# A change to a kernel

A Trainium2 kernel in raw Bass for eight cores. Each change is traced through the code before it is run; then its result is given, and at the end why.

## The inputs

From the reference program:

~~~python
D_MODEL = 1024
BATCH = 1
SEQ = 1024
DEPTH = 1
N_HEADS = 16
HEAD_DIM = 64
MIX_WIDTH = N_HEADS * HEAD_DIM
N_MIXERS = 2
SB_Q_BLOCK = 128
MOBA_BLOCK = 256
MOBA_TOPK = 3
MOBA_Q_CHUNK = 32
REL_BUCKETS = 32
REL_MAX_DIST = 128
LN_EPS = 1e-5
DEEPNORM_ALPHA = (2.0 * DEPTH) ** 0.25
DEEPNORM_BETA = (8.0 * DEPTH) ** -0.25
NEG_INF = -1e30
kernel_name = "hybrid_stickbreak_moba_deepnorm"
_drawn_inputs = setup_inputs
def setup_inputs(seed: int = 0) -> dict:
    key = jax.random.key(seed)
    kx, kin, kout, kg, kb, kr = jax.random.split(key, 6)
    x = jax.random.normal(kx, (BATCH, SEQ, D_MODEL), jnp.float32)
    w_in = jax.random.normal(kin, (DEPTH, D_MODEL, 4 * MIX_WIDTH), jnp.float32) * D_MODEL ** -0.5
    w_out = (jax.random.normal(kout, (DEPTH, MIX_WIDTH, D_MODEL), jnp.float32)
             * MIX_WIDTH ** -0.5 * DEEPNORM_BETA)
    ln_g = 1.0 + 0.02 * jax.random.normal(kg, (DEPTH, D_MODEL), jnp.float32)
    ln_b = 0.02 * jax.random.normal(kb, (DEPTH, D_MODEL), jnp.float32)
    rel_table = 0.2 * jax.random.normal(kr, (REL_BUCKETS, N_HEADS), jnp.float32)
    return {"x": x, "w_in": w_in, "w_out": w_out, "ln_g": ln_g, "ln_b": ln_b,
            "rel_table": rel_table}
def setup_inputs(seed=0):
    import zlib
    import numpy as np
    out = dict(_drawn_inputs(seed))
    spreads = {}
    factors = {}
    for name, (base, spread) in spreads.items():
        noise = np.random.default_rng([zlib.crc32(name.encode()), seed]).standard_normal(out[name].shape)
        drawn = base * np.exp(spread * noise) if base else spread * noise
        out[name] = __import__('jax').numpy.asarray(drawn.astype(out[name].dtype))
    for name, factor in factors.items():
        out[name] = (out[name] * factor).astype(out[name].dtype)
    return out
~~~

## The kernel

This version passes the check below. Parts that the changes do not touch are left out, as marked.

~~~python
from contextlib import ExitStack
import concourse.bass as bass
from concourse import mybir
F32 = mybir.dt.float32
F32R = mybir.dt.float32r
BF16 = mybir.dt.bfloat16
ALU = mybir.AluOpType
ACT = mybir.ActivationFunctionType
CORES = 8
P = 128
SEQ = 1024
DM = 1024
HEAD = 64
PAIRS = DM // (2 * HEAD)
KT = DM // P
ROWS = SEQ // CORES
LATE = ROWS // 2
HALF = SEQ // 2
QH = HALF // P
SCALE = float(HEAD) ** -0.5
ALPHA = 2.0 ** 0.25
EPS = 1e-5
QG_, K_, V_, WO_, RES_ = range(5)
FIRST = 2
V_PAIRS = 4
GROUPS = PAIRS // V_PAIRS
V_COLS = V_PAIRS * P
W_COLS = (slice(0, 2 * DM), slice(2 * DM, 3 * DM), slice(3 * DM, 3 * DM + KT * V_COLS))
W_SIZE = W_COLS[V_].stop
UNITS = tuple(tuple(slice(a, a + DM) for a in range(whole.start, whole.stop, DM)) for whole in W_COLS)
PIECE_STARTS = (0, 2, 4)
PIECES = tuple(slice(a * P, b * P) for a, b in zip(PIECE_STARTS, (*PIECE_STARTS[1:], KT)))
PIECE_AFTER = {1: 1, 3: 2}
FIRST_ORDER = ((0, 0), (1, 0), (0, 1), (1, 1), (0, 2), (1, 2), (0, 3), (1, 3), (0, 4), (0, 5), (1, 4), (0, 6), (1, 5),
               (0, 7), (1, 6), (1, 7))
HALVES = (0, 1)
SAME_WEIGHTS = (0, 2, 1)
PROJ = (0, 1)
ZB = (2, 3)
GB = 4
TB = (5, 6)
OB = 7
YB = PROJ
X_BUFS = 4
WARM_UP = 36
CHUNKS = 3
K_AFTER_TILES = {2: (0, 6), 5: (1, 2), 6: (1, 6)}
TILES_AFTER_K = {(0, 2): 0, (1, 0): 4, (1, 4): 5}
FIRST_TILES = 2
RAWS = 2
EARLY_RAWS = 3
SILUS = 3
OUT_ORDER = tuple(range(PAIRS))
STORES = (slice(0, HALF), slice(HALF, 3 * DM // 4), slice(3 * DM // 4, DM))
def schedule():
    def split(n, part):
        return [("split_w", n, (part, u)) for u in range(len(UNITS[part]))]
    def turn(p, *chunks):
        return [(step, p, i) for i in chunks for step in ("turn_w", "turn_read")]
    def tile(g, kt):
        return [("v", g, kt), ("v_read", g, kt)]
    first_v = split(0, V_)
    steps = [("first", 0, 0), *first_v[:3], ("k_read", 0, 0), ("k_read", 0, 1), first_v[3], ("own", 0, 0),
             *split(0, QG_), *split(2, K_)]
    steps += [("v_both", 0, 0), ("v_read", 0, 0), ("v_read", 0, 1), ("qg", 0, 0), ("qg", 0, 1), *split(1, QG_), ("v", 0, 2), ("turn_qg", 0, 0),
              ("v_read", 0, 2), *tile(0, 3), ("z", 0, 0), ("z", 0, 1), ("v", 0, 4), ("k_read", 1, 0),
              ("v_read", 0, 4), ("z", 0, 2), ("k_read", 1, 1), ("qg", 1, 0), ("qg", 1, 1), *turn(0, 0), ("v", 0, 5),
              *split(2, QG_), ("v_read", 0, 5), *turn(0, 1), ("turn_qg", 1, 0), *turn(0, 2), *tile(0, 6), ("z", 1, 0), ("z", 1, 1), *tile(0, 7), ("z", 1, 2)]
    steps += [("k", 2, (0, 0)), ("qg", 2, 0), ("qg", 2, 1), *split(3, QG_), *values(0), ("gate", 0, 0),
              ("k", 2, (0, 1)), ("k_read", 2, 0), ("turn_qg", 2, 0), *turn(1, 0), ("k", 2, (1, 0)), *turn(1, 1, 2),
              ("split_w", 1, (V_, 0)), ("k", 2, (1, 1)), ("k_read", 2, 1), *values(1), ("gate", 1, 0), *split(3, K_),
              ("z", 2, 0)]
    for p in range(3, V_PAIRS + 1):
        o = p - 1
        steps += [("qg", p, 0), ("z", o, 1), ("qg", p, 1), ("z", o, 2), *split(p + 1, QG_), ("k", p, (0, 0)),
                  *[("split_w", 1, (V_, 2))] * (p == 4), ("k", p, (0, 1)), ("k_read", p, 0), *turn(o, 0), ("turn_qg", p, 0), ("k", p, (1, 0)), *turn(o, 1, 2),
                  ("split_w", 1, (V_, 1 if p == 3 else 3)), ("k", p, (1, 1)), ("k_read", p, 1), *values(o),
                  ("gate", o, 0), *split(p + 1, K_), ("z", p, 0)]
    steps += [("v", 1, 0), ("z", 4, 1), ("z", 4, 2), ("v_read", 1, 0), *tile(1, 1), ("qg", 5, 0), ("qg", 5, 1),
              *split(6, QG_), *tile(1, 2), *turn(4, 0, 1), *tile(1, 3), *turn(4, 2), ("turn_qg", 5, 0), ("k", 5, (0, 0)),
              ("k", 5, (0, 1)), ("k_read", 5, 0), ("k", 5, (1, 0)), ("k", 5, (1, 1)), ("k_read", 5, 1), *split(6, K_),
              *tile(1, 4), ("z", 5, 0), *tile(1, 5), ("z", 5, 1), ("z", 5, 2), ("qg", 6, 0), ("qg", 6, 1),
              *split(7, QG_), *tile(1, 6), ("turn_qg", 6, 0), *tile(1, 7)]
    steps += [("k", 6, (0, 0)), ("split_wo", 0, 0), *values(4), ("gate", 4, 0), ("k", 6, (0, 1)), ("k_read", 6, 0),
              *turn(5, 0), ("split_wo", 1, 0), ("k", 6, (1, 0)), *turn(5, 1, 2), ("split_wo", 2, 0), ("k", 6, (1, 1)),
              ("k_read", 6, 1), *values(5), ("gate", 5, 0), *split(7, K_), ("z", 6, 0)]
    steps += [("qg", 7, 0), ("z", 6, 1), ("qg", 7, 1), ("z", 6, 2), ("split_wo", 3, 0), ("k", 7, (0, 0)),
              ("k", 7, (0, 1)), ("k_read", 7, 0), *turn(6, 0), ("turn_qg", 7, 0), ("split_wo", 4, 0), ("k", 7, (1, 0)),
              *turn(6, 1, 2), ("z", 7, 0), ("k", 7, (1, 1)), ("split_wo", 5, 0), ("k_read", 7, 1), ("res", 0, 0)]
    steps += [("values", 6, 0), ("values", 6, 1), ("out", 0, 0), ("out", 1, 0), ("z", 7, 1), ("z", 7, 2), ("o_read", 6, 0),
              ("o_read", 6, 1), ("gate", 6, 0), ("out", 0, 1), ("out", 1, 1), ("out", 2, 0), ("out", 2, 1), *turn(7, 0, 1),
              ("out", 3, 0), ("out", 3, 1), *turn(7, 2), ("split_wo", 6, 0), ("out", 4, 0), ("out", 4, 1),
              ("split_wo", 7, 0), *values(7), ("gate", 7, 0), ("out", 5, 0), ("out", 5, 1), ("residual", 0, 0),
              ("out", 6, 0), ("out", 6, 1), ("out", 7, 0), ("out", 7, 1)]
    return steps
def values(p):
    return [("values", p, 0), ("values", p, 1), ("o_read", p, 0), ("o_read", p, 1)]
STEPS = schedule()
RING = [(K_, 0, 0), (V_, 0, 0)] + [
    {"split_wo": (WO_, n, 0), "res": (RES_, 0, 0), "split_w": (i and i[0], n, i and i[1])}[step] for step, n, i in STEPS
    if step in ("split_wo", "res") or step == "split_w" and n]
RING_AT = {item: at for at, item in enumerate(RING)}
EARLY_RING = RING_AT[WO_, 0, 0]
RING_SLOT = [at % (EARLY_RAWS if at < EARLY_RING else RAWS) for at in range(len(RING))]
RING_BEFORE = [max((n for n in range(at) if RING_SLOT[n] == RING_SLOT[at]), default=None) for at in range(len(RING))]
RING_LOADS = [sum(RING_SLOT[n] == RING_SLOT[at] for n in range(1, at + 1)) for at in range(len(RING))]
LAST_THIRD = max(at for at in range(len(RING)) if RING_SLOT[at] == RAWS)
def stick_breaking_rows(nc, xT, xT_own, x_own, w_qg, w_k, w_v, w_out, ln_g, ln_b, identity, first_key, out):
    with ExitStack() as ctx:
        starts = {}
        def sb(name, shape, dt=F32):
            starts[name] = -(-nc.sbuf_base // 32) * 32
            return ctx.enter_context(nc.sbuf_tensor(name, shape, dt))
        def over(name, home, column, shape):
            return nc.alloc_sbuf_tensor_at(name, shape, F32, offset=starts[home] + 4 * column)
        def sem(name):
            return ctx.enter_context(nc.semaphore(name))
        ps = ctx.enter_context(nc.psum_tensor("ps", [P, 8, HALF], F32))
# ... lines 119 to 123 left out
        w_hi = sb("w_hi", [P, W_SIZE], F32R)
        w_lo = sb("w_lo", [P, W_SIZE], F32R)
        k_hi = sb("k_hi", [P, HALF], F32R)
        k_lo = sb("k_lo", [P, HALF], F32R)
        k_both = sb("k_both", [P, 2, HALF], F32R)
        q_diag = sb("q_diag", [P, 2, P], F32R)
        q_own = sb("q_own", [P, 2, 2, P], F32R)
        qg = sb("qg", [P, 2 * P])
        g_sig = sb("g_sig", [P, ROWS])
        silu = sb("silu", [P, SILUS, ROWS])
        vv = sb("vv", [P, KT, 2 * V_PAIRS, 2 * HEAD], F32R)
        keep = sb("keep", [P, CHUNKS, 1 + HALF])
# ... lines 136 to 142 left out
        ident = sb("ident", [P, P])
# ... lines 144 to 163 left out
        early_loaded = {key: sem(f"early_loaded_{('qg', 'k', 'v')[key[0]]}{key[1]}") for key in early_raw}
# ... lines 165 to 169 left out
        w_hi_done = [sem(f"w_hi_done_{n}") for n in ("qg", "k", "v")]
        w_split = [sem(f"w_split_{n}") for n in ("qg", "k", "v")]
# ... lines 172 to 174 left out
        v_done = sem("v_done")
        qg_done = sem("qg_done")
        qg_copied = sem("qg_copied")
        qg_turned = sem("qg_turned")
        q_hi_done = sem("q_hi_done")
        qg_split = sem("qg_split")
        k_hi_done = sem("k_hi_done")
        k_split = sem("k_split")
        v_hi_done = sem("v_hi_done")
        v_split = sem("v_split")
# ... lines 185 to 189 left out
        turned = sem("turned")
# ... lines 191 to 196 left out
        gated_parts = sem("gated_parts")
# ... lines 198 to 207 left out
        stored = sem("stored")
        def k_parts(p, h):
            return CHUNKS * p + (1, CHUNKS)[h]
        def hi_count(part, n, u):
            return len(UNITS[part]) * n + u + 1 if part != K_ else n + 1 + FIRST * (len(PIECES) - 1)
        def wait_split(engine, part, n, u):
            if part == WO_:
                engine.wait_ge(wo_split, WO_ORDER.index(n) + 1)
            elif part == RES_:
                engine.wait_ge(res_split, 1)
            elif part == K_ and n < FIRST:
                engine.wait_ge(piece_split, FIRST * (len(PIECES) - 1) + n + 1)
            else:
                engine.wait_ge(w_split[part], n - FIRST + 1 if part == K_ else len(UNITS[part]) * n + u + 1)
        def wo_parts(e):
            if e == 7:
                return [halves(t[:, 0, :]) for t in (x_hi, x_lo)]
            cols = (*UNITS[V_], *UNITS[QG_], *UNITS[K_])[e]
            return [halves(t[:, cols]) for t in (w_hi, w_lo)]
        def raw_of(part, n, u):
            if n == 0 and (part, u) in early_raw:
                return early_raw[part, u]
            slot = RING_SLOT[RING_AT[part, n, u]]
            return w_raw[:, slot, :] if slot < RAWS else third_raw[:, :]
        def halves(ap):
            return ap.rearrange("p (h c) -> p h c", h=2)
        def raw_sem(part, n, u):
            if n == 0 and (part, u) in early_raw:
                return early_loaded[part, u]
            return raw_loaded[RING_SLOT[RING_AT[part, n, u]]]
        def wait_raw(engine, part, n, u):
            if n == 0 and (part, u) in early_raw:
                engine.wait_ge(early_loaded[part, u], 16)
            else:
                at = RING_AT[part, n, u]
                engine.wait_ge(raw_loaded[RING_SLOT[at]], 16 * RING_LOADS[at])
        def v_bank(g, kt):
            return (PROJ if g or kt >= FIRST_TILES else ZB)[kt % 2]
        def turned_parts(i):
            tile, slot = ((wt0, 0), (wt1, 0), (wt1, 2))[i]
            return tile[:, :, slot, :], tile[:, :, slot + 1, :]
        def turn_bank(p, i):
            return TB[(CHUNKS * p + i) % 2]
        def value_tiles(j):
            return vv[:, j, :, 0:HEAD], vv[:, j, :, HEAD:2 * HEAD]
        def o_cols(head):
            return slice(2 * ROWS * head, 2 * ROWS * (head + 1))
        def mine(head):
            return slice(head * HEAD, (head + 1) * HEAD)
        def gated_hi(p):
            return gated_pair[:, p, 0, :]
        def gated_lo(p):
            return gated_pair[:, p, 1, :]
# ... lines 261 to 280 left out
            def load_piece(p, n):
                raw = k1_raw if p else raw_of(K_, 0, 0)
                sp.dma_start(raw[:, PIECES[n]], w_k[p, :, PIECES[n]]).then_inc(piece_loaded[p][n], 16)
# ... lines 284 to 325 left out
        def _(pe):
            def project_k(w_tiles, h, k, product, bank, last_product):
                w = w_tiles[product % 2][:, k * P:(k + 1) * P]
                x = (x_hi, x_hi, x_lo)[product][:, k, h * HALF:(h + 1) * HALF]
                last = k == KT - 1 and product == last_product
                mm = nc.tensor.matmul(ps[:, bank, :], w, x, start=(k == 0 and product == 0), stop=last)
                if last:
                    mm.then_inc(k_done, 1)
# ... lines 334 to 346 left out
            def keys(p, h, piece):
                if piece == 0:
                    wait_split(pe, K_, p, 0)
                    if p in K_AFTER_TILES:
                        g, kt = K_AFTER_TILES[p]
                        pe.wait_ge(v_split, KT * g + kt + h + 1)
                    else:
                        pe.wait_ge(k_split, k_parts(p - 1, h))
                for k in range(piece * KT // 2, (piece + 1) * KT // 2):
                    for product in SAME_WEIGHTS:
                        project_k((w_hi[:, W_COLS[K_]], w_lo[:, W_COLS[K_]]), h, k, product, PROJ[h], SAME_WEIGHTS[-1])
            def project_v(g, kt):
                if (g, kt - kt % 2) in TILES_AFTER_K:
                    pe.wait_ge(k_split, k_parts(TILES_AFTER_K[g, kt - kt % 2], kt % 2))
                else:
                    pe.wait_ge(v_split, KT * g + kt - 1)
                for k in range(KT):
                    if kt == 0 and k % 2 == 0:
                        wait_split(pe, V_, g, k // 2)
                    start = W_COLS[V_].start + k * V_COLS
                    for product in range(3):
                        x = (x_hi, x_hi, x_lo)[product][:, k, kt * P:(kt + 1) * P]
                        w = (w_hi, w_lo, w_hi)[product][:, start:start + V_COLS]
                        mm = nc.tensor.matmul(ps[:, PROJ[kt % 2], :], x, w, start=(k == 0 and product == 0),
                                              stop=(k == KT - 1 and product == 2))
                mm.then_inc(v_done, 1)
            def project_first_v():
                for k in range(KT):
                    if k % 2 == 0:
                        wait_split(pe, V_, 0, k // 2)
                    start = W_COLS[V_].start + k * V_COLS
                    for kt in range(FIRST_TILES):
                        for product in range(3):
                            x = (x_hi, x_hi, x_lo)[product][:, k, kt * P:(kt + 1) * P]
                            w = (w_hi, w_lo, w_hi)[product][:, start:start + V_COLS]
                            last = k == KT - 1 and product == 2
                            mm = nc.tensor.matmul(ps[:, ZB[kt], :], x, w, start=(k == 0 and product == 0), stop=last)
                            if last:
                                mm.then_inc(v_done, 1)
            def project_qg(p, piece):
                if piece == 0:
                    if p == 0:
                        pe.wait_ge(x_lo_done, KT + 2)
                    else:
                        pe.wait_ge(qg_copied, p)
                        pe.wait_ge(qg_split, p)
                wait_split(pe, QG_, p, piece)
                for k in range(piece * KT // 2, (piece + 1) * KT // 2):
                    for product in range(3):
                        x = (own_hi, own_hi, own_lo)[product][:, k, :]
                        w = (w_hi, w_lo, w_hi)[product][:, 2 * k * P:2 * (k + 1) * P]
                        last = k == KT - 1 and product == 2
                        mm = nc.tensor.matmul(ps[:, GB, 0:2 * P], x, w, start=(k == 0 and product == 0), stop=last)
                if piece == 1:
                    mm.then_inc(qg_done, 1)
            def turn_qg(p):
                if p == 0:
                    pe.wait_ge(consts_loaded, 32)
                else:
                    pe.wait_ge(qg_split, p)
                pe.wait_ge(qg_copied, p + 1)
                for i in range(2):
                    mm = nc.tensor.transpose(ps[:, GB, (2 + i) * P:(3 + i) * P], qg[:, i * P:(i + 1) * P], ident[:, :])
                mm.then_inc(qg_turned, 1)
            def scores(p, c):
                n = CHUNKS * p + c
                if c == 0:
                    pe.wait_ge(qg_split, p + 1)
                pe.wait_ge(k_split, n + 1)
                if n >= len(ZB):
                    pe.wait_ge(sigmoids_done, n - len(ZB) + 1)
                else:
                    pe.wait_ge(v_split, n + 1)
                products = 3 if c == 0 else 2
                for product in range(products):
                    if c == 0:
                        q = q_diag[:, (0, 0, 1)[product], :]
                        k = (k_hi, k_lo, k_hi)[product][:, :]
                    else:
                        q = q_own[:, c - 1, product, :]
                        k = k_both[:, c - 1, :]
                    mm = nc.tensor.matmul(ps[:, ZB[n % 2], :], q, k, start=(product == 0),
                                          stop=(product == products - 1))
                mm.then_inc(z_done, 1)
            def turn(p, i):
                n = CHUNKS * p + i
                pe.wait_ge(w_ready, n + 1)
                if n >= 2:
                    pe.wait_ge(turned_split, n - 1)
                else:
                    pe.wait_ge(k_split, k_parts(1, n))
                for t in range(QH):
                    mm = nc.tensor.transpose(ps[:, turn_bank(p, i), t * P:(t + 1) * P], take[:, i, t * P:(t + 1) * P],
                                             ident[:, :])
                mm.then_inc(turned, 1)
            def values(p, head):
                pe.wait_ge(turned_split, CHUNKS * p + 2 + head)
                if head == 0:
                    pe.wait_ge(v_split, KT * (p // V_PAIRS + 1))
                    if p:
                        pe.wait_ge(o_summed, 2 * p)
                cols = o_cols(head)
                whole = ps[:, OB, cols].rearrange("p (b s q) -> p b s q", b=2, s=2)
                for n, kt in enumerate([*range(QH, KT), *range(QH)]):
                    if kt >= QH:
                        o, w = ps[:, OB, cols], wt1[:, kt - QH, 2 * head:2 * head + 2, :]
                    else:
                        o, w = whole[:, :, 0, :], wt0[:, kt, :, mine(head)]
                    mm = nc.tensor.matmul(o, vv[:, kt, p % V_PAIRS * 2 + head, :], w, start=(n == 0), stop=(n == KT - 1))
                mm.then_inc(o_done, 1)
# ... lines 457 to 478 left out
            for step, p, i in STEPS:
# ... lines 480 to 483 left out
                elif step == "k":
                    keys(p, *i)
                elif step == "v":
                    project_v(p, i)
                elif step == "v_both":
                    project_first_v()
                elif step == "turn_qg":
# ... lines 491 to 502 left out
        def _(act):
            def copy(dst, src):
                return nc.scalar.activation(dst, src, ACT.Copy)
            def x_high(n):
                act.wait_ge(x_loaded[n % X_BUFS], 16 * (n // X_BUFS + (1 if n % X_BUFS else 0)))
                dst = x_hi[:, n, :] if n < KT else own_hi[:, :, :].rearrange("p k q -> p (k q)")
                copy(dst, x_raw[:, n % X_BUFS, :]).then_inc(x_hi_done, 1)
            def piece_high(p, n):
                act.wait_ge(piece_loaded[p][n], 16)
                raw, hi = (k1_raw, k1_hi) if p else (raw_of(K_, 0, 0), w_hi[:, W_COLS[K_]])
                copy(hi[:, PIECES[n]], raw[:, PIECES[n]]).then_inc(w_hi_done[K_], 1)
            def w_high(n, part, u):
                wait_raw(act, part, n, u)
                if part == QG_ and n:
                    act.wait_ge(qg_done, n)
                elif part == K_:
                    act.wait_ge(k_done, 2 * (n if n > FIRST else 1))
                elif part == V_ and n:
                    act.wait_ge(v_done, KT * n)
                copy(w_hi[:, UNITS[part][u]], raw_of(part, n, u)).then_inc(w_hi_done[part], 1)
            def k_high(p, h):
                act.wait_ge(k_done, 2 * p + h + 1)
                if p:
                    act.wait_ge(z_done, CHUNKS * p if h else CHUNKS * (p - 1) + 1)
                bank = (TB if p == 1 else PROJ)[h]
                if h == 0:
                    copy(k_hi[:, :], ps[:, bank, :]).then_inc(k_hi_done, 1)
                else:
                    for head in range(2):
                        copy(k_both[mine(head), head, :], ps[mine(head), bank, :]).then_inc(k_hi_done, 1)
            def v_high(g, j):
                act.wait_ge(v_done, KT * g + j + 1)
                if j == 0:
                    if g:
                        act.wait_ge(o_done, 2 * V_PAIRS * g)
                    else:
                        act.wait_ge(k_done, 2 * FIRST)
                src = ps[:, v_bank(g, j), :].rearrange("p (n d) -> p n d", d=HEAD)
                copy(value_tiles(j)[0], src).then_inc(v_hi_done, 1)
            def copy_qg(p):
                act.wait_ge(qg_done, p + 1)
                if p:
                    act.wait_ge(qg_turned, p)
                copy(qg[:, :], ps[:, GB, 0:2 * P]).then_inc(qg_copied, 1)
            def q_high(p):
                if p:
                    act.wait_ge(z_done, CHUNKS * p)
                    act.wait_ge(qg_split, p)
                else:
                    act.wait_ge(cleared, 2)
                act.wait_ge(qg_turned, p + 1)
                for head in range(2):
                    src = ps[mine(head), GB, 2 * P:3 * P]
                    copy(q_diag[mine(head), 0, mine(head)], src[:, 0:LATE])
                    copy(q_own[mine(head), head, 0, :], src)
                    copy(q_own[mine(1 - head), head, 0, :], src)
                nc.scalar.activation(g_sig[:, :], ps[:, GB, 3 * P:4 * P], ACT.Sigmoid).then_inc(q_hi_done, 1)
            def sigmoids(p, c):
                n = CHUNKS * p + c
                act.wait_ge(z_done, n + 1)
                if p and c == 0:
                    act.wait_ge(turned, CHUNKS * p)
                z = ps[:, ZB[n % 2], :]
                nc.scalar.activation(keep[:, c, 1:], z, ACT.Sigmoid, scale=-SCALE)
                nc.scalar.activation(take[:, c, :], z, ACT.Sigmoid, scale=SCALE).then_inc(sigmoids_done, 1)
            def turned_high(p, i):
                act.wait_ge(turned, CHUNKS * p + i + 1)
                if p and i == 0:
                    act.wait_ge(o_done, 2 * p)
                src = ps[:, turn_bank(p, i), :].rearrange("p (t q) -> p t q", t=QH)
                copy(turned_parts(i)[0], src).then_inc(turned_hi_done, 1)
            def move_o(p, head):
# ... lines 575 to 578 left out
                src = ps[other, OB, o_cols(head)].rearrange("p (b q) -> p b q", b=2)
                copy(osum[mine(head), :, :], src).then_inc(o_moved, 1)
            def wo_high(e):
                wait_raw(act, WO_, e, 0)
                if e < 4:
                    act.wait_ge(v_done, KT * GROUPS)
                elif e < 6:
                    act.wait_ge(qg_done, PAIRS)
                else:
                    act.wait_ge(k_done, 2 * PAIRS)
                copy(wo_parts(e)[0], halves(raw_of(WO_, e, 0))).then_inc(wo_hi_done, 1)
            act.wait_ge(cleared, 1)
            nc.scalar.activation(g_sig[:, 0:1], keep[:, 0, 0:1], ACT.Sigmoid)
            piece_high(0, 0)
            for h in HALVES:
                cols = slice(h * HALF, (h + 1) * HALF)
                act.wait_ge(x0_loaded[h], 16)
                copy(x_hi[:, 0, cols], x_raw[:, 0, cols]).then_inc(x_hi_done, 1)
            piece_high(1, 0)
            for n in range(1, KT):
# ... lines 599 to 602 left out
            for step, p, i in STEPS:
# ... lines 604 to 609 left out
                elif step == "res":
                    wait_raw(act, RES_, 0, 0)
                    act.wait_ge(consts_loaded, 32)
                    act.wait_ge(qg_done, PAIRS)
                    copy(ident_r[:, :], ident[:, :])
                    nc.scalar.activation(res_hi, raw_of(RES_, 0, 0), ACT.Copy, scale=ALPHA).then_inc(res_hi_done, 1)
                elif step == "qg" and i == 1:
                    copy_qg(p)
                elif step == "k_read":
                    k_high(p, i)
                elif step == "v_read":
                    v_high(p, i)
                elif step == "turn_qg":
                    q_high(p)
                elif step == "z":
                    sigmoids(p, i)
# ... lines 626 to 632 left out
        def _(dve):
            def x_low(n):
                dve.wait_ge(x_hi_done, n + 2)
                hi, lo = (x_hi[:, n, :], x_lo[:, n, :]) if n < KT else (
                    t[:, :, :].rearrange("p k q -> p (k q)") for t in (own_hi, own_lo))
                nc.vector.tensor_tensor(lo, x_raw[:, n % X_BUFS, :], hi.bitcast(F32),
                                        ALU.subtract).then_inc(x_lo_done, 1)
            def w_low(n, part, u):
                dve.wait_ge(w_hi_done[part], hi_count(part, n, u))
                cols = UNITS[part][u]
                nc.vector.tensor_tensor(w_lo[:, cols], raw_of(part, n, u), w_hi[:, cols].bitcast(F32),
                                        ALU.subtract).then_inc(w_split[part], 1)
            def k_low(p, h):
                bank = (TB if p == 1 else PROJ)[h]
                if h == 0:
                    dve.wait_ge(k_hi_done, CHUNKS * p + 1)
                    nc.vector.tensor_tensor(k_lo[:, :], ps[:, bank, :], k_hi[:, :].bitcast(F32),
                                            ALU.subtract).then_inc(k_split, 1)
                else:
                    for head in range(2):
                        dve.wait_ge(k_hi_done, CHUNKS * p + head + 2)
                        hi, lo = k_both[mine(head), head, :], k_both[mine(1 - head), head, :]
                        nc.vector.tensor_tensor(lo, ps[mine(head), bank, :], hi.bitcast(F32),
                                                ALU.subtract).then_inc(k_split, 1)
            def q_low(p):
                dve.wait_ge(q_hi_done, p + 1)
                if p >= SILUS:
                    dve.wait_ge(gated_parts, 2 * (p - SILUS + 1))
                for head in range(2):
                    src, hi = ps[mine(head), GB, 2 * P:3 * P], q_own[mine(head), head, 0, :].bitcast(F32)
                    nc.vector.tensor_tensor(q_diag[mine(head), 1, mine(head)], src[:, 0:LATE], hi[:, 0:LATE],
                                            ALU.subtract)
                    nc.vector.tensor_tensor(q_own[mine(head), head, 1, :], src, hi, ALU.subtract)
                nc.vector.tensor_tensor(silu[:, p % SILUS, :], ps[:, GB, 3 * P:4 * P], g_sig[:, :],
                                        ALU.mult).then_inc(qg_split, 1)
            def weights(p, c):
                n = CHUNKS * p + c
                dve.wait_ge(sigmoids_done, n + 1)
                if n == 0:
                    dve.wait_ge(consts_loaded, 32)
                if c:
                    dve.wait_ge(carried, 2 * (p + 1))
                kept, at = keep[:, c, 0:HALF], first[:, 1 + HALF:]
                if c == 0:
                    kept, at = keep[:, 0, :], first[:, 0:1 + HALF]
                nc.vector.tensor_tensor_scan(kept, kept, at, 1.0 if c else 0.0, ALU.mult, ALU.max).then_inc(scanned, 1)
                dve.wait_ge(scanned, n + 1)
                if c == 0:
                    for head in range(2):
                        nc.vector.tensor_copy(keep[0:LATE, 1 + head, 0:1],
                                              keep[mine(head), 0, HALF:]).then_inc(carried, 1)
                nc.vector.tensor_tensor(take[:, c, :], take[:, c, :], keep[:, c, 0:HALF], ALU.mult).then_inc(w_ready, 1)
# ... lines 685 to 714 left out
            for step, p, i in STEPS:
# ... lines 716 to 724 left out
                    x_low(KT)
                elif step == "k_read":
                    k_low(p, i)
                elif step == "turn_qg":
                    q_low(p)
                elif step == "z":
                    weights(p, i)
# ... lines 732 to 782 left out
WO_ORDER = [p for step, p, _ in STEPS if step == "split_wo"]
def kernel(x, w_in, w_out, ln_g, ln_b, rel_table):
# ... lines 785 to 790 left out
    q, k, v, g = (w_in[0].reshape(KT, P, 4, PAIRS, P)[:, :, n].transpose(2, 1, 0, 3) for n in range(4))
    shared = {
        "xT": rows.T.reshape(KT, P, SEQ),
        "w_qg": np.concatenate([q, g], axis=3).reshape(PAIRS, P, 2 * DM),
        "w_k": k.reshape(PAIRS, P, DM),
        "w_v": v.reshape(GROUPS, V_PAIRS, P, KT, P).transpose(0, 2, 3, 1, 4).reshape(GROUPS, P, KT * V_COLS),
        "w_out": w_out[0].reshape(PAIRS, P, DM),
# ... lines 798 to 817 left out
    args = [nc.dram_tensor(f"in_{n}", maps[0][n].shape, mybir.dt.from_np(maps[0][n].dtype), kind="ExternalInput").ap()
            for n in names]
    args.append(nc.dram_tensor("out_y", (ROWS, DM), F32, kind="ExternalOutput").ap())
# ... lines 821 to 827 left out
~~~

## The check

Each version is built for the chip and then run in the instruction-level simulator with its race detector on. The run must end, and the outputs must be finite and agree with the reference within bounds. A version can fail by a data race, a semaphore race, a deadlock, NaN or inf, wrong values, a read of memory that it has not written, or a refusal by the build. The simulator fills memory that was never written with NaN and refuses most reads of bytes that still belong to an earlier tile.

## Change 1, to the kernel above

~~~diff
--- before.py
+++ after.py
@@ -28,6 +28,8 @@
 W_COLS = (slice(0, 2 * DM), slice(2 * DM, 3 * DM), slice(3 * DM, 3 * DM + KT * V_COLS))
 W_SIZE = W_COLS[V_].stop
 UNITS = tuple(tuple(slice(a, a + DM) for a in range(whole.start, whole.stop, DM)) for whole in W_COLS)
+UNIT_COUNT = (4, 1, 4)
+DUOS = PAIRS // 2
 PIECE_STARTS = (0, 2, 4)
 PIECES = tuple(slice(a * P, b * P) for a, b in zip(PIECE_STARTS, (*PIECE_STARTS[1:], KT)))
 PIECE_AFTER = {1: 1, 3: 2}
@@ -54,39 +56,48 @@
 STORES = (slice(0, HALF), slice(HALF, 3 * DM // 4), slice(3 * DM // 4, DM))
 def schedule():
     def split(n, part):
-        return [("split_w", n, (part, u)) for u in range(len(UNITS[part]))]
+        return [("split_w", n, (part, u)) for u in range(UNIT_COUNT[part])]
+    def qg_splits(d, *units):
+        return [("split_w", d, (QG_, u)) for u in units]
     def turn(p, *chunks):
         return [(step, p, i) for i in chunks for step in ("turn_w", "turn_read")]
+    def v_tile(g, kt):
+        return [("v", g, (kt, piece)) for piece in (0, 1)]
     def tile(g, kt):
-        return [("v", g, kt), ("v_read", g, kt)]
+        return [*v_tile(g, kt), ("v_read", g, kt)]
     first_v = split(0, V_)
     steps = [("first", 0, 0), *first_v[:3], ("k_read", 0, 0), ("k_read", 0, 1), first_v[3], ("own", 0, 0),
-             *split(0, QG_), *split(2, K_)]
-    steps += [("v_both", 0, 0), ("v_read", 0, 0), ("v_read", 0, 1), ("qg", 0, 0), ("qg", 0, 1), *split(1, QG_), ("v", 0, 2), ("turn_qg", 0, 0),
-              ("v_read", 0, 2), *tile(0, 3), ("z", 0, 0), ("z", 0, 1), ("v", 0, 4), ("k_read", 1, 0),
-              ("v_read", 0, 4), ("z", 0, 2), ("k_read", 1, 1), ("qg", 1, 0), ("qg", 1, 1), *turn(0, 0), ("v", 0, 5),
-              *split(2, QG_), ("v_read", 0, 5), *turn(0, 1), ("turn_qg", 1, 0), *turn(0, 2), *tile(0, 6), ("z", 1, 0), ("z", 1, 1), *tile(0, 7), ("z", 1, 2)]
-    steps += [("k", 2, (0, 0)), ("qg", 2, 0), ("qg", 2, 1), *split(3, QG_), *values(0), ("gate", 0, 0),
-              ("k", 2, (0, 1)), ("k_read", 2, 0), ("turn_qg", 2, 0), *turn(1, 0), ("k", 2, (1, 0)), *turn(1, 1, 2),
+             *qg_splits(0, 0, 1), *split(2, K_)]
+    steps += [("v_both", 0, 0), ("v_read", 0, 0), ("v_read", 0, 1), ("qg", 0, 0), ("qg", 0, 1), *qg_splits(0, 2, 3),
+              *tile(0, 2), ("qg", 0, 2), ("qg", 0, 3), ("v", 0, (3, 0)), ("turn_qg", 0, 0), ("q_read", 0, 0), ("v", 0, (3, 1)),
+              ("v_read", 0, 3), *qg_splits(1, 0, 1), ("z", 0, 0), ("z", 0, 1), ("turn_qg", 1, 0), *v_tile(0, 4),
+              ("k_read", 1, 0), ("v_read", 0, 4), ("z", 0, 2), ("k_read", 1, 1), ("q_read", 1, 0), *tile(0, 5),
+              *turn(0, 0), ("z", 1, 0), ("z", 1, 1), *tile(0, 6), *turn(0, 1), ("z", 1, 2), ("qg", 1, 0), ("qg", 1, 1),
+              *turn(0, 2), *v_tile(0, 7), *qg_splits(1, 2, 3), ("v_read", 0, 7)]
+    steps += [("k", 2, (0, 0)), ("qg", 1, 2), ("qg", 1, 3), *values(0), ("gate", 0, 0), ("k", 2, (0, 1)), ("k_read", 2, 0),
+              ("turn_qg", 2, 0), ("q_read", 2, 0), *turn(1, 0), ("k", 2, (1, 0)), *turn(1, 1, 2),
               ("split_w", 1, (V_, 0)), ("k", 2, (1, 1)), ("k_read", 2, 1), *values(1), ("gate", 1, 0), *split(3, K_),
               ("z", 2, 0)]
-    for p in range(3, V_PAIRS + 1):
-        o = p - 1
-        steps += [("qg", p, 0), ("z", o, 1), ("qg", p, 1), ("z", o, 2), *split(p + 1, QG_), ("k", p, (0, 0)),
-                  *[("split_w", 1, (V_, 2))] * (p == 4), ("k", p, (0, 1)), ("k_read", p, 0), *turn(o, 0), ("turn_qg", p, 0), ("k", p, (1, 0)), *turn(o, 1, 2),
-                  ("split_w", 1, (V_, 1 if p == 3 else 3)), ("k", p, (1, 1)), ("k_read", p, 1), *values(o),
-                  ("gate", o, 0), *split(p + 1, K_), ("z", p, 0)]
-    steps += [("v", 1, 0), ("z", 4, 1), ("z", 4, 2), ("v_read", 1, 0), *tile(1, 1), ("qg", 5, 0), ("qg", 5, 1),
-              *split(6, QG_), *tile(1, 2), *turn(4, 0, 1), *tile(1, 3), *turn(4, 2), ("turn_qg", 5, 0), ("k", 5, (0, 0)),
+    steps += [("z", 2, 1), ("k", 3, (0, 0)), ("z", 2, 2), *qg_splits(2, 0, 1), ("k", 3, (0, 1)), ("k_read", 3, 0),
+              *turn(2, 0), ("turn_qg", 3, 0), ("q_read", 3, 0), ("k", 3, (1, 0)), *turn(2, 1, 2), ("split_w", 1, (V_, 1)),
+              ("qg", 2, 0), ("qg", 2, 1), ("k", 3, (1, 1)), ("k_read", 3, 1), *values(2), ("gate", 2, 0),
+              *qg_splits(2, 2, 3), *split(4, K_), ("z", 3, 0)]
+    steps += [("qg", 2, 2), ("z", 3, 1), ("qg", 2, 3), ("z", 3, 2), ("split_w", 1, (V_, 2)), ("k", 4, (0, 0)),
+              ("k", 4, (0, 1)), ("k_read", 4, 0), *turn(3, 0), ("turn_qg", 4, 0), ("q_read", 4, 0), ("k", 4, (1, 0)),
+              *turn(3, 1, 2), ("split_w", 1, (V_, 3)), ("k", 4, (1, 1)), ("k_read", 4, 1), *values(3), ("gate", 3, 0),
+              *split(5, K_), ("z", 4, 0)]
+    steps += [*v_tile(1, 0), ("z", 4, 1), ("z", 4, 2), ("v_read", 1, 0), *qg_splits(3, 0, 1), *tile(1, 1), *tile(1, 2),
+              *turn(4, 0, 1), *tile(1, 3), *turn(4, 2), ("turn_qg", 5, 0), ("q_read", 5, 0), ("k", 5, (0, 0)),
               ("k", 5, (0, 1)), ("k_read", 5, 0), ("k", 5, (1, 0)), ("k", 5, (1, 1)), ("k_read", 5, 1), *split(6, K_),
-              *tile(1, 4), ("z", 5, 0), *tile(1, 5), ("z", 5, 1), ("z", 5, 2), ("qg", 6, 0), ("qg", 6, 1),
-              *split(7, QG_), *tile(1, 6), ("turn_qg", 6, 0), *tile(1, 7)]
-    steps += [("k", 6, (0, 0)), ("split_wo", 0, 0), *values(4), ("gate", 4, 0), ("k", 6, (0, 1)), ("k_read", 6, 0),
-              *turn(5, 0), ("split_wo", 1, 0), ("k", 6, (1, 0)), *turn(5, 1, 2), ("split_wo", 2, 0), ("k", 6, (1, 1)),
-              ("k_read", 6, 1), *values(5), ("gate", 5, 0), *split(7, K_), ("z", 6, 0)]
-    steps += [("qg", 7, 0), ("z", 6, 1), ("qg", 7, 1), ("z", 6, 2), ("split_wo", 3, 0), ("k", 7, (0, 0)),
-              ("k", 7, (0, 1)), ("k_read", 7, 0), *turn(6, 0), ("turn_qg", 7, 0), ("split_wo", 4, 0), ("k", 7, (1, 0)),
-              *turn(6, 1, 2), ("z", 7, 0), ("k", 7, (1, 1)), ("split_wo", 5, 0), ("k_read", 7, 1), ("res", 0, 0)]
+              ("qg", 3, 0), ("qg", 3, 1), *qg_splits(3, 2, 3), *tile(1, 4), ("z", 5, 0), ("z", 5, 1), *tile(1, 5),
+              ("z", 5, 2), ("qg", 3, 2), ("qg", 3, 3), *v_tile(1, 6), ("res", 0, 0), ("split_wo", 0, 0), ("v_read", 1, 6),
+              ("turn_qg", 6, 0), ("q_read", 6, 0), *v_tile(1, 7), ("split_wo", 1, 0), ("v_read", 1, 7)]
+    steps += [("k", 6, (0, 0)), *values(4), ("gate", 4, 0), ("split_wo", 2, 0), ("k", 6, (0, 1)), ("k_read", 6, 0),
+              *turn(5, 0), ("k", 6, (1, 0)), *turn(5, 1, 2), ("split_wo", 3, 0), ("k", 6, (1, 1)), ("k_read", 6, 1),
+              *values(5), ("gate", 5, 0), *split(7, K_), ("z", 6, 0)]
+    steps += [("z", 6, 1), ("k", 7, (0, 0)), ("z", 6, 2), ("k", 7, (0, 1)), ("k_read", 7, 0), *turn(6, 0),
+              ("turn_qg", 7, 0), ("q_read", 7, 0), ("split_wo", 4, 0), ("k", 7, (1, 0)), *turn(6, 1, 2), ("z", 7, 0),
+              ("k", 7, (1, 1)), ("split_wo", 5, 0), ("k_read", 7, 1)]
     steps += [("values", 6, 0), ("values", 6, 1), ("out", 0, 0), ("out", 1, 0), ("z", 7, 1), ("z", 7, 2), ("o_read", 6, 0),
               ("o_read", 6, 1), ("gate", 6, 0), ("out", 0, 1), ("out", 1, 1), ("out", 2, 0), ("out", 2, 1), *turn(7, 0, 1),
               ("out", 3, 0), ("out", 3, 1), *turn(7, 2), ("split_wo", 6, 0), ("out", 4, 0), ("out", 4, 1),
@@ -98,9 +109,9 @@
 STEPS = schedule()
 RING = [(K_, 0, 0), (V_, 0, 0)] + [
     {"split_wo": (WO_, n, 0), "res": (RES_, 0, 0), "split_w": (i and i[0], n, i and i[1])}[step] for step, n, i in STEPS
-    if step in ("split_wo", "res") or step == "split_w" and n]
+    if step in ("split_wo", "res") or step == "split_w" and (n or i in ((QG_, 2), (QG_, 3)))]
 RING_AT = {item: at for at, item in enumerate(RING)}
-EARLY_RING = RING_AT[WO_, 0, 0]
+EARLY_RING = RING_AT[WO_, 2, 0]
 RING_SLOT = [at % (EARLY_RAWS if at < EARLY_RING else RAWS) for at in range(len(RING))]
 RING_BEFORE = [max((n for n in range(at) if RING_SLOT[n] == RING_SLOT[at]), default=None) for at in range(len(RING))]
 RING_LOADS = [sum(RING_SLOT[n] == RING_SLOT[at] for n in range(1, at + 1)) for at in range(len(RING))]
@@ -128,8 +139,7 @@
         k_both = sb("k_both", [P, 2, HALF], F32R)
         q_diag = sb("q_diag", [P, 2, P], F32R)
         q_own = sb("q_own", [P, 2, 2, P], F32R)
-        qg = sb("qg", [P, 2 * P])
-        g_sig = sb("g_sig", [P, ROWS])
+        qg = sb("qg", [P, 4 * P])
         silu = sb("silu", [P, SILUS, ROWS])
         vv = sb("vv", [P, KT, 2 * V_PAIRS, 2 * HEAD], F32R)
         keep = sb("keep", [P, CHUNKS, 1 + HALF])
@@ -209,7 +219,7 @@
         def k_parts(p, h):
             return CHUNKS * p + (1, CHUNKS)[h]
         def hi_count(part, n, u):
-            return len(UNITS[part]) * n + u + 1 if part != K_ else n + 1 + FIRST * (len(PIECES) - 1)
+            return UNIT_COUNT[part] * n + u + 1 if part != K_ else n + 1 + FIRST * (len(PIECES) - 1)
         def wait_split(engine, part, n, u):
             if part == WO_:
                 engine.wait_ge(wo_split, WO_ORDER.index(n) + 1)
@@ -218,11 +228,13 @@
             elif part == K_ and n < FIRST:
                 engine.wait_ge(piece_split, FIRST * (len(PIECES) - 1) + n + 1)
             else:
-                engine.wait_ge(w_split[part], n - FIRST + 1 if part == K_ else len(UNITS[part]) * n + u + 1)
+                engine.wait_ge(w_split[part], n - FIRST + 1 if part == K_ else UNIT_COUNT[part] * n + u + 1)
+        def unit_cols(part, u):
+            return UNITS[part][u % len(UNITS[part])]
         def wo_parts(e):
             if e == 7:
                 return [halves(t[:, 0, :]) for t in (x_hi, x_lo)]
-            cols = (*UNITS[V_], *UNITS[QG_], *UNITS[K_])[e]
+            cols = (*UNITS[QG_], *UNITS[V_], *UNITS[K_])[e]
             return [halves(t[:, cols]) for t in (w_hi, w_lo)]
         def raw_of(part, n, u):
             if n == 0 and (part, u) in early_raw:
@@ -241,6 +253,9 @@
             else:
                 at = RING_AT[part, n, u]
                 engine.wait_ge(raw_loaded[RING_SLOT[at]], 16 * RING_LOADS[at])
+        def turned_qg(p):
+            at = p % 2 * 2 * P
+            return ps[:, GB, at:at + P], ps[:, GB, at + P:at + 2 * P]
         def v_bank(g, kt):
             return (PROJ if g or kt >= FIRST_TILES else ZB)[kt % 2]
         def turned_parts(i):
@@ -355,12 +370,13 @@
                 for k in range(piece * KT // 2, (piece + 1) * KT // 2):
                     for product in SAME_WEIGHTS:
                         project_k((w_hi[:, W_COLS[K_]], w_lo[:, W_COLS[K_]]), h, k, product, PROJ[h], SAME_WEIGHTS[-1])
-            def project_v(g, kt):
-                if (g, kt - kt % 2) in TILES_AFTER_K:
-                    pe.wait_ge(k_split, k_parts(TILES_AFTER_K[g, kt - kt % 2], kt % 2))
-                else:
-                    pe.wait_ge(v_split, KT * g + kt - 1)
-                for k in range(KT):
+            def project_v(g, kt, piece):
+                if piece == 0:
+                    if (g, kt - kt % 2) in TILES_AFTER_K:
+                        pe.wait_ge(k_split, k_parts(TILES_AFTER_K[g, kt - kt % 2], kt % 2))
+                    else:
+                        pe.wait_ge(v_split, KT * g + kt - 1)
+                for k in range(piece * KT // 2, (piece + 1) * KT // 2):
                     if kt == 0 and k % 2 == 0:
                         wait_split(pe, V_, g, k // 2)
                     start = W_COLS[V_].start + k * V_COLS
@@ -369,7 +385,8 @@
                         w = (w_hi, w_lo, w_hi)[product][:, start:start + V_COLS]
                         mm = nc.tensor.matmul(ps[:, PROJ[kt % 2], :], x, w, start=(k == 0 and product == 0),
                                               stop=(k == KT - 1 and product == 2))
-                mm.then_inc(v_done, 1)
+                if piece == 1:
+                    mm.then_inc(v_done, 1)
             def project_first_v():
                 for k in range(KT):
                     if k % 2 == 0:
@@ -383,30 +400,30 @@
                             mm = nc.tensor.matmul(ps[:, ZB[kt], :], x, w, start=(k == 0 and product == 0), stop=last)
                             if last:
                                 mm.then_inc(v_done, 1)
-            def project_qg(p, piece):
-                if piece == 0:
-                    if p == 0:
+            def project_qg(d, u):
+                if u == 0:
+                    if d == 0:
                         pe.wait_ge(x_lo_done, KT + 2)
                     else:
-                        pe.wait_ge(qg_copied, p)
-                        pe.wait_ge(qg_split, p)
-                wait_split(pe, QG_, p, piece)
-                for k in range(piece * KT // 2, (piece + 1) * KT // 2):
+                        pe.wait_ge(qg_split, 2 * d)
+                wait_split(pe, QG_, d, u)
+                for n in range(2):
+                    k = 2 * u + n
+                    start = UNITS[QG_][u % 2].start + n * 4 * P
                     for product in range(3):
                         x = (own_hi, own_hi, own_lo)[product][:, k, :]
-                        w = (w_hi, w_lo, w_hi)[product][:, 2 * k * P:2 * (k + 1) * P]
-                        last = k == KT - 1 and product == 2
-                        mm = nc.tensor.matmul(ps[:, GB, 0:2 * P], x, w, start=(k == 0 and product == 0), stop=last)
-                if piece == 1:
-                    mm.then_inc(qg_done, 1)
+                        w = (w_hi, w_lo, w_hi)[product][:, start:start + 4 * P]
+                        mm = nc.tensor.matmul(ps[:, GB, :], x, w, start=(k == 0 and product == 0),
+                                              stop=(k == KT - 1 and product == 2))
+                mm.then_inc(qg_done, 1)
             def turn_qg(p):
                 if p == 0:
                     pe.wait_ge(consts_loaded, 32)
-                else:
+                pe.wait_ge(qg_copied, p // 2 + 1)
+                if p % 2:
                     pe.wait_ge(qg_split, p)
-                pe.wait_ge(qg_copied, p + 1)
-                for i in range(2):
-                    mm = nc.tensor.transpose(ps[:, GB, (2 + i) * P:(3 + i) * P], qg[:, i * P:(i + 1) * P], ident[:, :])
+                for i in range(2 * (p % 2), 2 * (p % 2) + 2):
+                    mm = nc.tensor.transpose(ps[:, GB, i * P:(i + 1) * P], qg[:, i * P:(i + 1) * P], ident[:, :])
                 mm.then_inc(qg_turned, 1)
             def scores(p, c):
                 n = CHUNKS * p + c
@@ -484,7 +501,7 @@
                 elif step == "k":
                     keys(p, *i)
                 elif step == "v":
-                    project_v(p, i)
+                    project_v(p, *i)
                 elif step == "v_both":
                     project_first_v()
                 elif step == "turn_qg":
@@ -513,13 +530,13 @@
                 copy(hi[:, PIECES[n]], raw[:, PIECES[n]]).then_inc(w_hi_done[K_], 1)
             def w_high(n, part, u):
                 wait_raw(act, part, n, u)
-                if part == QG_ and n:
-                    act.wait_ge(qg_done, n)
+                if part == QG_ and (n or u > 1):
+                    act.wait_ge(qg_done, UNIT_COUNT[QG_] * n + u - 1)
                 elif part == K_:
                     act.wait_ge(k_done, 2 * (n if n > FIRST else 1))
                 elif part == V_ and n:
                     act.wait_ge(v_done, KT * n)
-                copy(w_hi[:, UNITS[part][u]], raw_of(part, n, u)).then_inc(w_hi_done[part], 1)
+                copy(w_hi[:, unit_cols(part, u)], raw_of(part, n, u)).then_inc(w_hi_done[part], 1)
             def k_high(p, h):
                 act.wait_ge(k_done, 2 * p + h + 1)
                 if p:
@@ -539,29 +556,32 @@
                         act.wait_ge(k_done, 2 * FIRST)
                 src = ps[:, v_bank(g, j), :].rearrange("p (n d) -> p n d", d=HEAD)
                 copy(value_tiles(j)[0], src).then_inc(v_hi_done, 1)
-            def copy_qg(p):
-                act.wait_ge(qg_done, p + 1)
-                if p:
-                    act.wait_ge(qg_turned, p)
-                copy(qg[:, :], ps[:, GB, 0:2 * P]).then_inc(qg_copied, 1)
+            def copy_qg(d):
+                act.wait_ge(qg_done, UNIT_COUNT[QG_] * (d + 1))
+                if d:
+                    act.wait_ge(qg_turned, 2 * d)
+                copy(qg[:, :], ps[:, GB, :]).then_inc(qg_copied, 1)
             def q_high(p):
                 if p:
                     act.wait_ge(z_done, CHUNKS * p)
                     act.wait_ge(qg_split, p)
                 else:
                     act.wait_ge(cleared, 2)
+                if p >= SILUS:
+                    act.wait_ge(gated_parts, 2 * (p - SILUS + 1))
                 act.wait_ge(qg_turned, p + 1)
+                q, g = turned_qg(p)
                 for head in range(2):
-                    src = ps[mine(head), GB, 2 * P:3 * P]
+                    src = q[mine(head), :]
                     copy(q_diag[mine(head), 0, mine(head)], src[:, 0:LATE])
                     copy(q_own[mine(head), head, 0, :], src)
                     copy(q_own[mine(1 - head), head, 0, :], src)
-                nc.scalar.activation(g_sig[:, :], ps[:, GB, 3 * P:4 * P], ACT.Sigmoid).then_inc(q_hi_done, 1)
+                nc.scalar.activation(silu[:, p % SILUS, :], g, ACT.Sigmoid).then_inc(q_hi_done, 1)
             def sigmoids(p, c):
                 n = CHUNKS * p + c
                 act.wait_ge(z_done, n + 1)
-                if p and c == 0:
-                    act.wait_ge(turned, CHUNKS * p)
+                if p:
+                    act.wait_ge(turned, CHUNKS * (p - 1) + c + 1)
                 z = ps[:, ZB[n % 2], :]
                 nc.scalar.activation(keep[:, c, 1:], z, ACT.Sigmoid, scale=-SCALE)
                 nc.scalar.activation(take[:, c, :], z, ACT.Sigmoid, scale=SCALE).then_inc(sigmoids_done, 1)
@@ -580,15 +600,15 @@
                 copy(osum[mine(head), :, :], src).then_inc(o_moved, 1)
             def wo_high(e):
                 wait_raw(act, WO_, e, 0)
-                if e < 4:
+                if e < 2:
+                    act.wait_ge(qg_done, UNIT_COUNT[QG_] * DUOS)
+                elif e < 6:
                     act.wait_ge(v_done, KT * GROUPS)
-                elif e < 6:
-                    act.wait_ge(qg_done, PAIRS)
                 else:
                     act.wait_ge(k_done, 2 * PAIRS)
                 copy(wo_parts(e)[0], halves(raw_of(WO_, e, 0))).then_inc(wo_hi_done, 1)
             act.wait_ge(cleared, 1)
-            nc.scalar.activation(g_sig[:, 0:1], keep[:, 0, 0:1], ACT.Sigmoid)
+            nc.scalar.activation(silu[:, 0, 0:1], keep[:, 0, 0:1], ACT.Sigmoid)
             piece_high(0, 0)
             for h in HALVES:
                 cols = slice(h * HALF, (h + 1) * HALF)
@@ -610,16 +630,16 @@
                 elif step == "res":
                     wait_raw(act, RES_, 0, 0)
                     act.wait_ge(consts_loaded, 32)
-                    act.wait_ge(qg_done, PAIRS)
+                    act.wait_ge(qg_done, UNIT_COUNT[QG_] * DUOS)
                     copy(ident_r[:, :], ident[:, :])
                     nc.scalar.activation(res_hi, raw_of(RES_, 0, 0), ACT.Copy, scale=ALPHA).then_inc(res_hi_done, 1)
-                elif step == "qg" and i == 1:
+                elif step == "qg" and i == UNIT_COUNT[QG_] - 1:
                     copy_qg(p)
                 elif step == "k_read":
                     k_high(p, i)
                 elif step == "v_read":
                     v_high(p, i)
-                elif step == "turn_qg":
+                elif step == "q_read":
                     q_high(p)
                 elif step == "z":
                     sigmoids(p, i)
@@ -639,7 +659,7 @@
                                         ALU.subtract).then_inc(x_lo_done, 1)
             def w_low(n, part, u):
                 dve.wait_ge(w_hi_done[part], hi_count(part, n, u))
-                cols = UNITS[part][u]
+                cols = unit_cols(part, u)
                 nc.vector.tensor_tensor(w_lo[:, cols], raw_of(part, n, u), w_hi[:, cols].bitcast(F32),
                                         ALU.subtract).then_inc(w_split[part], 1)
             def k_low(p, h):
@@ -656,15 +676,13 @@
                                                 ALU.subtract).then_inc(k_split, 1)
             def q_low(p):
                 dve.wait_ge(q_hi_done, p + 1)
-                if p >= SILUS:
-                    dve.wait_ge(gated_parts, 2 * (p - SILUS + 1))
+                q, g = turned_qg(p)
                 for head in range(2):
-                    src, hi = ps[mine(head), GB, 2 * P:3 * P], q_own[mine(head), head, 0, :].bitcast(F32)
+                    src, hi = q[mine(head), :], q_own[mine(head), head, 0, :].bitcast(F32)
                     nc.vector.tensor_tensor(q_diag[mine(head), 1, mine(head)], src[:, 0:LATE], hi[:, 0:LATE],
                                             ALU.subtract)
                     nc.vector.tensor_tensor(q_own[mine(head), head, 1, :], src, hi, ALU.subtract)
-                nc.vector.tensor_tensor(silu[:, p % SILUS, :], ps[:, GB, 3 * P:4 * P], g_sig[:, :],
-                                        ALU.mult).then_inc(qg_split, 1)
+                nc.vector.tensor_tensor(silu[:, p % SILUS, :], g, silu[:, p % SILUS, :], ALU.mult).then_inc(qg_split, 1)
             def weights(p, c):
                 n = CHUNKS * p + c
                 dve.wait_ge(sigmoids_done, n + 1)
@@ -725,7 +743,7 @@
                     x_low(KT)
                 elif step == "k_read":
                     k_low(p, i)
-                elif step == "turn_qg":
+                elif step == "q_read":
                     q_low(p)
                 elif step == "z":
                     weights(p, i)
@@ -791,7 +809,7 @@
     q, k, v, g = (w_in[0].reshape(KT, P, 4, PAIRS, P)[:, :, n].transpose(2, 1, 0, 3) for n in range(4))
     shared = {
         "xT": rows.T.reshape(KT, P, SEQ),
-        "w_qg": np.concatenate([q, g], axis=3).reshape(PAIRS, P, 2 * DM),
+        "w_qg": np.concatenate([q[0::2], g[0::2], q[1::2], g[1::2]], axis=3).reshape(DUOS, P, UNIT_COUNT[QG_] * DM),
         "w_k": k.reshape(PAIRS, P, DM),
         "w_v": v.reshape(GROUPS, V_PAIRS, P, KT, P).transpose(0, 2, 3, 1, 4).reshape(GROUPS, P, KT * V_COLS),
         "w_out": w_out[0].reshape(PAIRS, P, DM),
~~~

### Trace

1. The diff in order.
   - Constants: `UNIT_COUNT = (4, 1, 4)`, `DUOS = 4`.
   - `schedule()`: query/gate projections run per duo in four units; `v` is in two pieces; `q_read` is split from `turn_qg`; `res` and `split_wo` move earlier.
   - Ring: units (QG_,2) and (QG_,3) of duo 0 join; `EARLY_RING` moves to WO 2.
   - SBUF: `qg` grows to 4P, `g_sig` goes.
   - `hi_count`, `wait_split`, `unit_cols`: counts by 4, columns by `u % 2`.
   - `wo_parts`: homes permuted. `turned_qg`: halves of bank 4.
   - PE: `project_v` pieces, `project_qg` 512 columns wide, `turn_qg` in place.
   - ACT: `w_high`, `copy_qg`, `q_high` (sigmoid into `silu`), `sigmoids` wait, `wo_high` waits, the start activation, `res`.
   - DVE: `w_low` columns, `q_low` in place. Host: `w_qg` layout.

2. Host layout and matmul shapes. `q[0::2]` is (4, 128, 8, 128); four of these on axis 3 give (4, 128, 8, 512), reshaped to 4096 columns. Unit u holds k = 2u and 2u+1. In `project_qg`, u=3, n=1 gives k=7 and start 1024+512=1536, ending at 2048, within `W_COLS[QG_]`. The output is 512 fp32, one bank, which is the Trainium skill's limit (PSUM page). `load_w` is left out, so its source slice for u=2,3 cannot be read. The slices used on chip close.

3. Does a new weight unit overwrite one in use? `act.wait_ge(qg_done, UNIT_COUNT[QG_] * n + u - 1)`: unit number 4n+u replaces number 4n+u-2, which is done at count 4n+u-1. For (0,2) that is 1, (1,0) 3, (3,3) 14. DVE writes `w_lo` only after `w_hi_done` reaches 4n+u+1, so it inherits the wait. PE waits `w_split` at 4n+u+1. STEPS emits units in increasing order, so the counts name the right units. Closed.

4. Ring. The order is K0, V0u0, K2, Q0u2, Q0u3, Q1u0..u3 (5 to 8), V1u0, K3, Q2u0, Q2u1, V1u1, Q2u2, Q2u3, K4, V1u2, V1u3, K5, Q3u0, Q3u1, K6, Q3u2, Q3u3, RES (25), WO0 (26), WO1 (27), WO2 (28), WO3, K7, WO4 to WO7. `EARLY_RING` is 28. Slots: 25→1, 26→2, 27→0, 28→0, 29→1. `RING_BEFORE[28]` is 27 and `RING_BEFORE[29]` is 25, both split earlier in STEPS. Load counts come from the same list. Every earlier occupant is split earlier, so no cycle arises from slot order. `LAST_THIRD` becomes 26, WO0, which `wait_split` accepts. Its use and `third_raw`'s home are in omitted lines.

5. Bank 4 (GB). Transposes now land on the projection's own columns. Is the data copied first? `pe.wait_ge(qg_copied, p // 2 + 1)` says yes. For odd p, `pe.wait_ge(qg_split, p)` holds PE until ACT and DVE have finished reading pair p-1, so there is no collision in the bank. A new duo waits `qg_split` 2d: for d=1, 2; d=3, 6. `turn_qg(5)` precedes ("qg",3,0), and `turn_qg(6)` follows ("qg",3,3). A transpose may clear bits for the whole bank, but no turn lies between units of an open duo: turn 1 precedes duo 1, turn 2 follows ("qg",1,3), turn 3 precedes duo 2 and turn 4 follows ("qg",2,3). Closed.

6. `qg` in SBUF: `copy_qg(d)` waits `qg_done` 4(d+1) and `qg_turned` 2d, so both earlier turns have read it. `turned_qg(p)` returns q at 0 or 256 and g 128 further, matching q0 g0 q1 g1.

7. `silu`. ACT now writes the slot first. Readers in `gate` of pair p-3 are covered by `act.wait_ge(gated_parts, 2 * (p - SILUS + 1))`: p=3 needs 2, p=6 needs 8, p=7 needs 10. Gate 3 precedes `q_read` 6 and gate 4 precedes `q_read` 7 in STEPS, so the wait can be met. DVE then multiplies in place after `q_hi_done`, with one PSUM and one SBUF input, which is legal. The early write `silu[:, 0, 0:1]` is followed by ACT's own overwrite. `q_low`'s removed wait is inherited through `q_hi_done`.

8. `sigmoids` has a looser wait: `turned >= CHUNKS * (p - 1) + c + 1`. For (1,0) it is 1. `turned` 1 follows `w_ready` 1, the last reader of `keep[:, 0, ...]` and writer of `take[:, 0]`. The carry copies read `keep[mine, 0, HALF:]` and are issued before that multiply on DVE, a strict FIFO by the Trainium skill (TensorE page), so the multiply's increment covers them.
   Could the carry of pair 1 overwrite column 0 of chunk 2 while pair 0's chunk 2 is read? `dve.wait_ge(scanned, n + 1)` stands between: the pair 1 scan follows the pair 0 multiplies on DVE. Closed.

9. Deadlock with that wait. ("z",1,1) comes before turn(0,1). ACT waits `turned` 2. PE goes on: scores(1,1) needs `sigmoids_done` 3, v(0,6) needs `v_split` 5 (read 0,4, earlier on ACT), turn(0,1) needs `w_ready` 2 and `k_split` 6, all earlier. So ACT is released.
   ("z",1,2) waits `turned` 3. PE first does qg(1,0) and qg(1,1), needing `qg_split` 2 and `w_split` 5 and 6, both earlier; then turn(0,2) needs `turned_split` 1 and `w_ready` 3, both earlier. Released. Pairs 2 to 7 turn the previous pair before their sigmoids.

10. Opening order. ACT's split of (0,2) needs `qg_done` 1, from PE after `v_both`. `q_read` 0 needs turn 0, after v(0,(3,0)), which waits `k_split` 3 from `k_read` (0,1). `k_read` (1,0) needs `z_done` 1. `q_read` 1 needs `z_done` 3 and `qg_turned` 2, both reachable. No loop.

11. Projection banks 0 and 1. The tile/key order is still v2..v7, k2, k3, k4, v(1,0..3), k5, v(1,4..7), k6, k7, so `K_AFTER_TILES` and `TILES_AFTER_K` hold. The wait sits in piece 0 and the increment in piece 1. Closed.

12. Output weights. WO 0 and 1 take QG columns after `qg_done` 16; 2 to 5 take V columns after `v_done` 16; 6 takes K columns after `k_done` 16. All fit the new homes. `res` waits `qg_done` 16, available since ("qg",3,3) precedes it. Its destinations are defined in omitted lines, so moving it ahead of turns 6 and 7 rests partly on those. SBUF grows by 1024-512=512 bytes per partition; the total cannot be formed.

13. The riskiest new access is ACT's earlier rewrite of `keep` and `take`; it is closed by the per-chunk `turned` wait together with the `scanned` wait. No printed line yields a fault. Remaining doubt lies in omitted overlays and `load_w`. The forecast is a pass.

Verdict before the run: it passes the check (chance of passing: 77 in 100).

### Result

The version passed the check. It also gave the right result on a Trainium2 chip.

## Why change 1 passed

A near version deadlocked:

~~~text
DeadlockException: Deadlock detected!
simulate(): machine quiescent with 23 timeline(s) still parked — deadlock:
  core 0 I-106: parked on SemWait { wait: SyncWait { sync_type: semaphore, id: 127, ant_name: Some("w_split_qg"), wait_mode: sem_ge_imm, wait_value: Some(7), wait_reg: None }, receive_overhead_ns: 0 }
  core 0 I-1876: parked on SemWait { wait: SyncWait { sync_type: semaphore, id: 148, ant_name: Some("turned"), wait_mode: sem_ge_imm, wait_value: Some(3), wait_reg: None }, receive_overhead_ns: 8 }
[cut]
~~~

From that version to this one:

~~~diff
--- before.py
+++ after.py
@@ -581,6 +581,6 @@
                 n = CHUNKS * p + c
                 act.wait_ge(z_done, n + 1)
-                if p and c == 0:
-                    act.wait_ge(turned, CHUNKS * p)
+                if p:
+                    act.wait_ge(turned, CHUNKS * (p - 1) + c + 1)
                 z = ps[:, ZB[n % 2], :]
                 nc.scalar.activation(keep[:, c, 1:], z, ACT.Sigmoid, scale=-SCALE)
~~~

The most fragile place is ScalarE's entry into pair 1. In STEPS, ("z",1,0) and ("z",1,1) stand before `*turn(0, 1)`, and `*turn(0, 2)` comes after ("z",1,2), ("qg",1,0) and ("qg",1,1).

In the near version `if p and c == 0: act.wait_ge(turned, CHUNKS * p)` asks for `turned` 3 at ("z",1,0). That is the message's I-1876. TensorE can supply 2, from turns (0,0) and (0,1). It then reaches scores(1,2), n = 5, which waits for `sigmoids_done` 4. That increment comes from the ScalarE step being held, and turn(0,2) lies behind scores(1,2). The cycle follows from the printed waits and the order of STEPS. TensorE's own wait is not in the shown part of the message, so that end is inferred.

I-106, waiting for `w_split_qg` 7, is a follower: the split of unit (1,2) comes later in STEPS. It is likely the load that reuses ring slot 1.

`act.wait_ge(turned, CHUNKS * (p - 1) + c + 1)` asks for 1, 2 and 3 chunk by chunk. `turned` 1 exists before ("z",1,0), so `sigmoids_done` 4 arrives and TensorE goes on. Each wait still covers its own chunk's rewrite of `take`. The rule comes from the code.

The trace in hindsight. Step 9 decided it, with step 8 for the safety of the earlier rewrite. Step 9 leaves one link unsaid: scores(1,2), between turn(0,1) and qg(1,0), needs `sigmoids_done` 4, which ("z",1,0) gives once `turned` is 1. That link is the near version's cycle.

Step 8 rests the carry's read on VectorE queue order. Steps 2, 4, 7 and 12 touch left-out lines: `load_w`, the use of `LAST_THIRD`, `gate`, the destinations of `res`, and the SBUF total. The pass settles these for this version in the simulator, and the chip run gave the right result.

To carry over. When a step order is changed so that one chunk's consumer runs ahead of the previous round's last chunk, list for each wait the steps its producer engine must pass first, and check that none needs the waiting step's own increment.
